# A change to a kernel

A Trainium2 kernel in raw Bass. Each change is traced through the code before it is run; then its result is given, and at the end why.

## The inputs

From the reference program:

~~~python
D_MODEL = 1024
BATCH = 1
SEQ = 512
DEPTH = 2
DEC_BATCH = 8
DEC_SEQ = 8
PAST_LEN = 4096
PAGE_SIZE = 128
CONV_WIDTH = 512
CONV_K = 3
RET_HEADS = 4
RET_DK = 128
RET_DV = 256
RET_QK_WIDTH = RET_HEADS * RET_DK
RET_V_WIDTH = RET_HEADS * RET_DV
RET_CHUNK = 128
MEM_LEN = 256
MEM_HEADS = 4
MEM_HEAD_DIM = 128
MEM_WIDTH = MEM_HEADS * MEM_HEAD_DIM
N_BRANCH = 3
D_FF = 4 * D_MODEL
ROPE_BASE = 10000.0
LN_EPS = 1e-5
GN_EPS = 1e-6
DEEPNORM_ALPHA = (2 * DEPTH) ** 0.25
DEEPNORM_BETA = (8 * DEPTH) ** -0.25
SPLITS = (CONV_WIDTH, CONV_WIDTH, CONV_WIDTH, RET_QK_WIDTH, RET_QK_WIDTH,
          RET_V_WIDTH, RET_V_WIDTH, MEM_WIDTH, N_BRANCH * D_MODEL)
IN_WIDTH = sum(SPLITS)
kernel_name = "hybrid_conv_retention_memory_deepnorm_step"
_drawn_inputs = setup_inputs
def setup_inputs(seed: int = 0) -> dict:
    key = jax.random.key(seed)
    ks = jax.random.split(key, 24)
    f32 = jnp.float32
    nrm = lambda k, shape, scale: jax.random.normal(k, shape, f32) * scale
    return {
        "x_prompt": nrm(ks[0], (BATCH, SEQ, D_MODEL), 1.0),
        "x_sample": nrm(ks[1], (DEC_BATCH, DEC_SEQ, D_MODEL), 1.0),
        "cache_mem_k": nrm(ks[2], (DEPTH, DEC_BATCH, MEM_LEN, MEM_HEADS, MEM_HEAD_DIM), 1.0),
        "cache_mem_v": nrm(ks[3], (DEPTH, DEC_BATCH, MEM_LEN, MEM_HEADS, MEM_HEAD_DIM), 1.0),
        "state_conv": nrm(ks[4], (DEPTH, DEC_BATCH, CONV_K - 1, CONV_WIDTH), 1.0),
        "state_ret": nrm(ks[5], (DEPTH, DEC_BATCH, RET_HEADS, RET_DK, RET_DV), RET_DK ** -0.5),
        "mem_prompt": nrm(ks[6], (BATCH, MEM_LEN, D_MODEL), 1.0),
        "w_in": nrm(ks[7], (DEPTH, D_MODEL, IN_WIDTH), D_MODEL ** -0.5),
        "b_gate": nrm(ks[8], (DEPTH, N_BRANCH * D_MODEL), 0.02),
        "conv_w": nrm(ks[9], (DEPTH, CONV_K, CONV_WIDTH), CONV_K ** -0.5),
        "ret_gn_g": 1.0 + nrm(ks[10], (DEPTH, RET_V_WIDTH), 0.02),
        "w_conv_out": nrm(ks[11], (DEPTH, CONV_WIDTH, D_MODEL), CONV_WIDTH ** -0.5),
        "w_ret_out": nrm(ks[12], (DEPTH, RET_V_WIDTH, D_MODEL), RET_V_WIDTH ** -0.5),
        "w_mem_out": nrm(ks[13], (DEPTH, MEM_WIDTH, D_MODEL), MEM_WIDTH ** -0.5),
        "w_out": nrm(ks[14], (DEPTH, D_MODEL, D_MODEL), DEEPNORM_BETA * D_MODEL ** -0.5),
        "w_mem_kv": nrm(ks[15], (DEPTH, D_MODEL, 2 * MEM_WIDTH), D_MODEL ** -0.5),
        "ln1_g": 1.0 + nrm(ks[16], (DEPTH, D_MODEL), 0.02),
        "ln1_b": nrm(ks[17], (DEPTH, D_MODEL), 0.02),
        "w_up": nrm(ks[18], (DEPTH, D_MODEL, D_FF), D_MODEL ** -0.5),
        "w_down": nrm(ks[19], (DEPTH, D_FF, D_MODEL), DEEPNORM_BETA * D_FF ** -0.5),
        "ln2_g": 1.0 + nrm(ks[20], (DEPTH, D_MODEL), 0.02),
        "ln2_b": nrm(ks[21], (DEPTH, D_MODEL), 0.02),
    }
def setup_inputs(seed=0):
    import zlib
    import numpy as np
    out = dict(_drawn_inputs(seed))
    spreads = {}
    factors = {'b_gate': 8.0, 'ret_gn_g': 8.0}
    for name, (base, spread) in spreads.items():
        noise = np.random.default_rng([zlib.crc32(name.encode()), seed]).standard_normal(out[name].shape)
        drawn = base * np.exp(spread * noise) if base else spread * noise
        out[name] = __import__('jax').numpy.asarray(drawn.astype(out[name].dtype))
    for name, factor in factors.items():
        out[name] = (out[name] * factor).astype(out[name].dtype)
    return out
~~~

## The kernel

This version passes the check below. Parts that the changes do not touch are left out, as marked.

~~~python
import numpy as np
import concourse.bass as bass
from concourse import mybir
F32 = mybir.dt.float32
F32R = mybir.dt.float32r
ALU = mybir.AluOpType
ACT = mybir.ActivationFunctionType
AX = mybir.AxisListType
DEPTH = 2
D = 1024
SEQ, NB, TS = 512, 8, 8
NS = NB * TS
N = NS + SEQ
HALF = N // 2
P = 128
KT = D // P
CW, H, DK, DV, ML = 512, 4, 128, 256, 256
CHUNK = 128
NCH = SEQ // CHUNK
ALPHA = (2 * DEPTH) ** 0.25
LN_EPS, GN_EPS = 1e-5, 1e-6
ATT_SCALE = P ** -0.5
RET_SCALE = DK ** -0.5
LOG_G = [float(np.log1p(-np.exp2(-5.0 - h))) for h in range(H)]
G_CHUNK = [float(np.exp(CHUNK * g)) for g in LOG_G]
G_TS = [float(np.exp(TS * g)) for g in LOG_G]
PAD = NB * (TS + 2) + SEQ + 2
C_CB, C_CC, C_CH, C_RQ, C_MQ, C_GATE = 0, 512, 1024, 1536, 4608, 5120
# ... lines 29 to 34 stand in the diff
K_SIN = K_COS + N
K_DMP = K_SIN + N
K_DMS = K_DMP + H * P
K_QDP = K_DMS + H * NS
K_QDS = K_QDP + H * P
# ... lines 40 to 47 stand in the diff
for _c in range(NCH):
    SIDE[0] += [("sc", _c), ("kv", _c)]
    SIDE[1] += [("kt", _c), ("kv", _c)]
    SIDE[2] += [("o", _c), ("ot", _c)]
    SIDE[3] += [("o", _c), ("ot", _c)]
SIDE[0] += [("sc", "s")] + [("kvs", _b) for _b in range(NB)]
SIDE[1] += [("kt", "s")] + [("kvs", _b) for _b in range(NB)]
SIDE[2] += [("oT", "s"), ("o", "s"), ("ot", "s")]
SIDE[3] += [("o", "s")]
for _h in range(H):
    for _b in (0, 1):
        SIDE[2 * (_h % 2) + _b] += [("qk", _h), ("pt", _h)] + [("pv", _h)] * (_b == 0)
SIDE[0] += [("qk", "s"), ("pt", "s")]
SIDE[1] += [("pv", "s")]
# ... lines 62 to 70 stand in the diff
def layers(nc, xT, memT, kT_cache, v_cache, conv_state, ret_state, w_in, w_conv_out, w_ret_out,
           w_mem_out, w_out, w_mem_kv, w_up, w_down, vectors, table,
           yT, kT_new, v_new, conv_new, ret_prompt, ret_sample):
    at = [(nc.sbuf_base + 31) // 32 * 32]
    def place(name, shape, dt, offset=None):
        size = 4 * int(np.prod(shape[1:]))
        if offset is None:
            offset, at[0] = at[0], at[0] + (size + 31) // 32 * 32
        return nc.alloc_sbuf_tensor_at(name, shape, dt, offset=offset)
# ... lines 80 to 84 left out
    x_hi = place("x_hi", [P, KT, N], F32R)
    x_lo = place("x_lo", [P, KT, N], F32R)
    a_bhi = here()
    b_hi = place("b_hi", [P, KT, N], F32R)
    a_blo = here()
    b_lo = place("b_lo", [P, KT, N], F32R)
# ... lines 91 to 99 left out
    S = place("S", [P, H, DV], F32, a_r + 8192)
    on = place("on", [P, H, DV], F32, a_r + 12288)
    prod = place("prod", [P, 512], F32, a_r + 16384)
    a_g = here()
# ... lines 104 to 109 left out
    def c_at(name, shape, dt, first):
        return place(name, shape, dt, a_c + 4 * first)
    qT = c_at("qT", [P, H, N], F32, 0)
    kT = c_at("kT", [P, H, N], F32, 2304)
    v = c_at("v", [P, 5, H * DV], F32, 4608)
    km = c_at("km", [P, H, ML], F32, 9728)
    vm = c_at("vm", [P, 2, CW], F32, 10752)
    s_in_c = c_at("s_in_c", [P, 2, H, DV], F32, 9728)
    mt_hi = c_at("mt_hi", [P, KT, ML], F32R, 0)
    mt_lo = c_at("mt_lo", [P, KT, ML], F32R, 2304)
    mt_raw = c_at("mt_raw", [P, KT, ML], F32, 4608)
    mq = c_at("mq", [P, H, N], F32, 0)
    cc = c_at("cc", [P, H, N], F32, 2304)
    pr = c_at("pr", [P, 2, 4, ML], F32, 4608)
    sT = c_at("sT", [P, 2, H, NS], F32, 4608)
    pT_s = c_at("pT_s", [P, 2, H, NS], F32, 5120)
    pr_s = c_at("pr_s", [P, H, ML], F32, 5632)
    pT = c_at("pT", [P, 2, SEQ], F32, 6656)
    kv_c = c_at("kv_c", [P, 2, 1024], F32, 7680)
    kv_z = c_at("kv_z", [P, 2, 1024], F32, 2304)
# ... lines 130 to 139 stand in the diff
    hist = place("hist", [P, H, NB, 2], F32)
    tail = place("tail", [P, H, 2 * (NB + 1)], F32)
    mx = place("mx", [P, 2, H], F32)
    nb = place("nb", [P, 2, H], F32)
    rs = place("rs", [P, 2, H], F32)
    ri = place("ri", [P, 2, H], F32)
    bst = place("bst", [P, H, 6], F32)
    mv = place("mv", [P, H, 2], F32)
# ... lines 148 to 157 stand in the diff
        return vec[:, i:i + 1]
    def s_in(b):
        return s_in_g[:, :, :] if b % 3 == 2 else s_in_c[:, b % 3, :, :]
    def kv_slot(i):
# ... lines 162 to 164 left out
    qb = nc.alloc_psum_tensor("qb", [P, 4, 512], F32)
    def pair(par):
        return gp[:, 2 * par:2 * par + 2, 0:HALF]
    def halves(ap):
        return ap.rearrange("p (a b) -> p a b", a=2)
    sem = nc.alloc_semaphore
# ... lines 171 to 176 left out
    side_full = [sem(f"side_full{i}") for i in range(4)]
    side_free = [sem(f"side_free{i}") for i in range(4)]
# ... lines 179 to 201 left out
    std_in = sem("std_in")
    b_ready = sem("b_ready")
    nb_ready = sem("nb_ready")
# ... lines 205 to 213 stand in the diff
    relu_in = sem("relu_in")
    hid_ready = sem("hid_ready")
    km_out, st_out, tail_out, y_out = sem("km_out"), sem("st_out"), sem("tail_out"), sem("y_out")
    def filled(eng, l, bank, tag):
        eng.wait_ge(side_full[bank], use(l, bank, tag))
    def drained(eng, l, bank, tag):
        eng.wait_ge(side_free[bank], use(l, bank, tag) + 1)
# ... lines 221 to 225 left out
    def _(sp):
        def load(l, t, slot, src):
            sp.wait_ge(split_done, l * TILES + t + 1)
            rows = src.shape[0] * src.shape[1] // P
            sp.dma_start(stage[:, slot, 0:rows * P].rearrange("p (k c) -> p k c", k=rows),
                         src.rearrange("l (k p) c -> p (l k) c", p=P)).then_inc(stage_full[slot], 16)
        def four(l, t, w, col, rows=slice(0, D)):
# ... lines 233 to 260 left out
        sp.wait_ge(km_out, 32 * DEPTH)
# ... lines 262 to 266 left out
    def _(pool):
        pool.sem_inc(split_done, RING)
        with pool.Fori(0, DEPTH * TILES // RING) as it:
            for s in range(RING):
                pool.wait_ge(tile_done, it * RING + s + 1)
                pool.wait_ge(stage_full[s], it * 16 + 16)
                pool.sem_inc(split_begun, 1)
                nc.gpsimd.tensor_scalar(w_hi[:, s, :], stage[:, s, :], 1.0, 1.0, ALU.mult, ALU.mult).then_inc(hi_done, 1)
                pool.wait_ge(hi_done, it * RING + s + 1)
                nc.gpsimd.tensor_tensor(w_lo[:, s, :], stage[:, s, :], w_hi[:, s, :].bitcast(F32),
                                        ALU.subtract).then_inc(split_done, 1)
    @block.tensor
    def _(pe):
        mm = nc.tensor.matmul
        pe.sem_inc(tile_done, RING)
# ... lines 282 to 294 left out
        def tiles_of(buf, first=None):
# ... lines 296 to 303 left out
        def take(l, bank, tag):
            pe.wait_ge(side_free[bank], use(l, bank, tag))
        def f32(out, lhsT, rhs, start=True, stop=True, shared=False):
            return mm(out, lhsT, rhs, start=start, stop=stop, **({"skip_group_check": True} if shared else {}))
# ... lines 308 to 312 left out
        with pe.Fori(0, DEPTH) as l:
# ... lines 314 to 316 left out
            with pe.Fori(0, 2) as j:
                for i in (0, 2):
                    pe.wait_ge(split_done, l * TILES + j * 4 + T_RV + i + 2 + RING)
                    for t in (1, 2, 3, 4, 0):
                        first = 0 if t == 0 else NS + (t - 1) * P
# ... lines 322 to 464 left out
            def qk(h):
                b0 = 2 * (h % 2)
                for bank in (0, 1):
# ... lines 468 to 471 left out
                    last.then_inc(side_full[b0 + bank], 1)
            def pt(h):
                b0 = 2 * (h % 2)
                pe.wait_ge(p_ready, l * 5 + h + 1)
                for m in (0, 1):
# ... lines 477 to 479 left out
                    last.then_inc(side_full[b0 + m], 1)
            def pv(h):
                b0 = 2 * (h % 2)
                drained(pe, l, b0, ("pt", h))
                drained(pe, l, b0 + 1, ("pt", h))
                for m in (0, 1):
                    last = f32(qb[:, b0, :], vm[:, m, h * P:(h + 1) * P], pT[:, m, :], start=(m == 0), stop=(m == 1))
                last.then_inc(side_full[b0], 1)
# ... lines 488 to 508 left out
            for b in range(NB):
# ... lines 510 to 517 left out
                last.then_inc(side_full[0] if b == NB - 1 else kv_used, 1)
            conv(10)
            drained(pe, l, 0, ("qk", "s"))
            for bank in (2, 3):
# ... lines 522 to 525 left out
                last.then_inc(side_full[bank], 1)
# ... lines 527 to 532 left out
            last.then_inc(side_full[0], 1)
            conv(12)
            drained(pe, l, 0, ("pt", "s"))
            take(l, 1, ("pv", "s"))
            for b in range(NB):
# ... lines 538 to 546 left out
                last.then_inc(side_full[1] if b == NB - 1 else kv_used, 1)
            conv(14, 15)
            with pe.Fori(0, 2) as j:
                for i in range(4):
                    product(l, j * 8 + T_AM + 16 + i, j * 4 + (T_AM + 16 + i) // 2, i, *X)
# ... lines 552 to 594 stand in the diff
        act_fn = nc.scalar.activation
        act.dma_start(table_sb[:, :], table).then_inc(table_in, 16)
        act.dma_start(r[:, :, :], xT.rearrange("(k p) n -> p k n", p=P)).then_inc(x_in, 16)
        def free_pair(ins, i):
            ins.then_inc(pair_free[i % 2], 1)
        def gate_tile(l, t, i, br, tile):
            tile_is_done(act, l, t)
            ins = act_fn(halves(gate[:, i, :]), pair(i % 2), ACT.Sigmoid, bias=vcol(V_BG + br * KT + tile))
            free_pair(ins, i)
        act.wait_ge(table_in, 16)
        with act.Fori(0, DEPTH) as l:
# ... lines 606 to 609 left out
            for i in range(8):
                tile_is_done(act, l, T_RQK + i)
                act.wait_ge(rot_done, l * 8 + i + 1)
                act_fn(halves(rot[:, i % 2, 0, :]), pair(i % 2), ACT.Copy)
                act_fn(halves(rot[0:64, i % 2, 1, :]), gp[64:128, 2 * (i % 2):2 * (i % 2) + 2, 0:HALF], ACT.Copy)
                act_fn(halves(rot[64:128, i % 2, 1, :]), gp[0:64, 2 * (i % 2):2 * (i % 2) + 2, 0:HALF],
                       ACT.Copy).then_inc(rot_in, 1)
                act.wait_ge(rot_in, l * 8 + i + 1)
                act.sem_inc(pair_free[i % 2], 1)
# ... lines 619 to 623 left out
            for i in range(4):
                cols = slice(i * 2 * P, (i + 1) * 2 * P)
                act.wait_ge(values_done, l * 4 + i + 1)
                act_fn(v[:, 1:5, cols], gp[:, 0:2, :].rearrange("p a (b c) -> p (a b) c", b=2), ACT.Copy).then_inc(v_ready, 1)
                act.wait_ge(v_ready, l * 8 + 2 * i + 1)
                act.sem_inc(pair_free[0], 1)
                tile_is_done(act, l, T_RV + 2 * i + 1)
                act_fn(v[:, 0, cols], gp[:, 2, 0:2 * P], ACT.Copy).then_inc(v_ready, 1)
                act.wait_ge(v_ready, l * 8 + 2 * i + 2)
                act.sem_inc(pair_free[1], 1)
            def sigmoid(i):
# ... lines 635 to 637 left out
                act_fn(halves(tmp[:, i % 2, :]), pair(i % 2), ACT.Sigmoid).then_inc(sig_in, 1)
            def root(c, p):
                act.wait_ge(var_in, l * 5 + c + 1)
                act_fn(sd[0:p, :], ve[0:p, :], ACT.Sqrt).then_inc(std_in, 1)
            act.wait_ge(vec_in, l * 16 + 16)
            act.wait_ge(rot_done, l * 8 + 8 + 2)
            for c in range(NCH):
# ... lines 645 to 647 left out
                for bank in (2, 3):
                    filled(act, l, bank, ("ot", c))
                    act_fn(oT[:, 4 * (bank - 2):4 * (bank - 1), NS + c * P:NS + (c + 1) * P],
                           qb[:, bank, :].rearrange("p (a b) -> p a b", a=4), ACT.Copy).then_inc(oT_ready, 1)
                    act.wait_ge(oT_ready, l * 8 + 2 * c + bank - 1)
                    act.sem_inc(side_free[bank], 1)
            drained(act, l, 0, ("kv", NCH - 1))
            drained(act, l, 1, ("kv", NCH - 1))
# ... lines 656 to 658 left out
            for b in range(NB):
                if b == 4:
                    gate_tile(l, T_RO + 1, 1, 1, 1)
                drained(act, l, 0, ("kvs", b))
                drained(act, l, 1, ("kvs", b))
# ... lines 664 to 671 left out
            drained(act, l, 1, ("kvs", NB - 1))
            drained(act, l, 2, ("oT", "s"))
# ... lines 674 to 681 left out
            for i in range(4):
                tile_is_done(act, l, T_KV + i)
                act_fn(km[:, i, :], gp[:, 2 * (i % 2), 0:ML], ACT.Copy).then_inc(km_ready, 1)
                act.wait_ge(km_ready, l * 8 + i + 1)
                act.sem_inc(pair_free[i % 2], 1)
            for i in (0, 2):
                tile_is_done(act, l, T_KV + 5 + i)
                for m in range(2):
                    act_fn(vm[:, m, i * P:(i + 2) * P], gp[:, 2 * m, 0:2 * P], ACT.Copy).then_inc(km_ready, 1)
                    act.wait_ge(km_ready, l * 8 + 4 + i + m + 1)
                    act.sem_inc(pair_free[m], 1)
            act.dma_start(kT_new[bass.ds(l, 1), :, :, :].rearrange("l p h m -> (l p) h m"), km[:, :, :]).then_inc(km_out, 16)
            act.dma_start(v_new[bass.ds(l, 1), :, :].rearrange("l (m p) c -> p (l m) c", p=P), vm[:, :, :]).then_inc(km_out, 16)
            for t0, buf, s in ((T_MQ, mq, mq_ready), (T_CC, cc, cc_in)):
                for i in range(4):
                    tile_is_done(act, l, t0 + i)
                    act_fn(halves(buf[:, i, :]), pair(i % 2), ACT.Copy).then_inc(s, 1)
                    act.wait_ge(s, l * 4 + i + 1)
                    act.sem_inc(pair_free[i % 2], 1)
# ... lines 701 to 719 left out
            def exps(n, banks, width, p, out):
                act.wait_ge(nb_ready, l * 5 + n + 1)
                for t in range(4):
                    ins = act_fn(out[0:p, t, :], qb[0:p, banks[t // 2], (t % 2) * ML:(t % 2 + 1) * ML], ACT.Exp,
                                 bias=nb[0:p, n % 2, t:t + 1], scale=ATT_SCALE, accum_out=rs[0:p, n % 2, t:t + 1])
                    if t % 2:
                        ins.then_inc(side_free[banks[t // 2]], 1)
# ... lines 727 to 729 left out
            def transposed(h):
                b0 = 2 * (h % 2)
                for m in range(2):
# ... lines 733 to 735 left out
                    act_fn(pT[:, m, :], qb[:, b0 + m, :], ACT.Copy).then_inc(side_free[b0 + m], 1)
# ... lines 737 to 758 left out
            filled(act, l, 0, ("pt", "s"))
            act_fn(pT_s[:, :, :, :].rearrange("p a b c -> p (a b c)"), qb[:, 0, :], ACT.Copy).then_inc(side_free[0], 1)
            for i in range(2 * KV_RING + 3, 2 * NB):
                cache_next(i)
            act.wait_ge(km_out, l * 32 + 32)
            act.wait_ge(tail_out, l * 16 + 16)
            for j in range(2):
                for i in range(4):
                    if i == 0:
# ... lines 768 to 785 stand in the diff
                    act_fn(x_hi[:, k, :], r[:, k, :], ACT.Identity, bias=vcol(b + k)).then_inc(xh_in, 1)
                for k in range(KT):
                    act.wait_ge(x_ready, l * 16 + 8 * x + 8 + k + 1)
                    ins = act_fn(r[:, k, :], r[:, k, :], ACT.Identity, bias=vcol(b + k))
                    if x == 0:
                        ins.then_inc(act_step, 1)
                        act.wait_ge(act_step, k + 1)
                        ins = act_fn(r[:, k, :], r[:, k, :], ACT.Copy, scale=ALPHA)
                    ins.then_inc(r_ready, 1)
            act.sem_clear(act_step)
            norm(0)
            with act.Fori(0, 4) as g:
                for i in range(8):
                    tile_is_done(act, l, g * 16 + T_FF + i)
                    act.wait_ge(hid_ready, l * 32 + g * 8 + i + 1)
                    act_fn(halves(relu[:, i % 2, :]), pair(i % 2), ACT.Relu).then_inc(relu_in, 1)
                    act.wait_ge(relu_in, l * 32 + g * 8 + i + 1)
                    act.sem_inc(pair_free[i % 2], 1)
# ... lines 804 to 806 left out
    def _(dve):
        vec_ = nc.vector
        steps = [0]
        def link(ins):
            steps[0] += 1
            ins.then_inc(dve_step, 1)
            dve.wait_ge(dve_step, steps[0])
# ... lines 814 to 816 left out
        for i in range(2):
            dve.sem_inc(pair_free[i], 1)
        for i in range(4):
            dve.sem_inc(side_free[i], 1)
        dve.sem_inc(rot_done, 2)
        dve.sem_inc(hid_ready, 2)
# ... lines 823 to 827 left out
        with dve.Fori(0, DEPTH) as l:
            dve.sem_clear(dve_step)
            steps[0] = 0
            for i in range(8):
# ... lines 832 to 835 left out
                vec_.tensor_tensor(dst, rot[:, i % 2, 0, :], rot[:, i % 2, 1, :], ALU.add).then_inc(rot_done, 1)
            def swish(i):
                dve.wait_ge(sig_in, l * 8 + i + 1)
                vec_.scalar_tensor_tensor(halves(sil[:, i, :]), pair(i % 2), vcol(V_GN + i), halves(tmp[:, i % 2, :]),
                                          ALU.mult, ALU.mult).then_inc(pair_free[i % 2], 1)
            dve.wait_ge(vec_in, l * 16 + 16)
            def group_norm(c, p, between=lambda: None):
                for h in range(H):
                    if h % 2 == 0:
                        filled(dve, l, 2 + h // 2, ("o", c))
                    ins = vec_.bn_stats(bst[0:p, h, :], qb[0:p, 2 + h // 2, (h % 2) * DV:(h % 2 + 1) * DV])
                link(ins)
                for h in range(H):
                    ins = vec_.bn_aggr(mv[0:p, h, :], bst[0:p, h, :])
                link(ins)
                vec_.tensor_scalar(ve[0:p, :], mv[0:p, :, 1], GN_EPS, None, ALU.add).then_inc(var_in, 1)
# ... lines 852 to 855 left out
                for h in range(H):
                    ins = vec_.tensor_scalar(on[0:p, h, :], qb[0:p, 2 + h // 2, (h % 2) * DV:(h % 2 + 1) * DV],
                                             mv[0:p, h, 0:1], rstd[0:p, h:h + 1], ALU.subtract, ALU.mult)
                    if h % 2:
                        ins.then_inc(side_free[2 + h // 2], 1)
            link(vec_.memset(S[:, :, :], 0.0))
            for c in range(NCH):
# ... lines 863 to 866 left out
                vec_.tensor_tensor(sc[:, :, :], qb[:, 0, :].rearrange("p (a b) -> p a b", a=H),
                                   const3(K_DMP, H, P), ALU.mult).then_inc(side_free[0], 1)
                filled(dve, l, 1, ("kt", c))
                vec_.tensor_tensor(kn[:, :].rearrange("p (a b) -> p a b", a=H), qb[:, 1, :].rearrange("p (a b) -> p a b", a=H),
                                   const3(K_KDP, H, 1).to_broadcast([P, H, P]), ALU.mult).then_inc(side_free[1], 1)
                swish(2 * c)
                def state():
                    for bank in (0, 1):
                        filled(dve, l, bank, ("kv", c))
                        for h in (2 * bank, 2 * bank + 1):
                            ins = vec_.scalar_tensor_tensor(S[:, h, :], S[:, h, :], G_CHUNK[h],
                                                            qb[:, bank, (h % 2) * DV:(h % 2 + 1) * DV], ALU.mult, ALU.add)
                        ins.then_inc(side_free[bank], 1)
                group_norm(c, P, between=state)
                swish(2 * c + 1)
                drained(dve, l, 1, ("kv", c))
            def gated(k):
# ... lines 884 to 888 left out
                split(b_hi[:, k, NS:N], b_lo[:, k, NS:N], t).then_inc(b_ready, 1)
            link(vec_.tensor_tensor(qd[:, :, 0:NS], qT[:, :, 0:NS], const3(K_QDS, H, NS), ALU.mult))
            filled(dve, l, 0, ("sc", "s"))
            vec_.tensor_tensor(sc[0:NS, :, 0:NS], qb[0:NS, 0, 0:H * NS].rearrange("p (a b) -> p a b", a=H),
                               const3(K_DMS, H, NS, NS), ALU.mult).then_inc(side_free[0], 1)
# ... lines 894 to 897 left out
            for b in range(NB):
# ... lines 899 to 903 left out
                if b >= 1:
                    state_of = b - 1
                    for bank in (0, 1):
                        filled(dve, l, bank, ("kvs", state_of))
                        for h in (2 * bank, 2 * bank + 1):
                            s = s_in(state_of)[:, h, :]
                            ins = vec_.scalar_tensor_tensor(s, s, G_TS[h], qb[:, bank, (h % 2) * DV:(h % 2 + 1) * DV],
# ... lines 911 to 913 left out
            for bank in (0, 1):
                filled(dve, l, bank, ("kvs", NB - 1))
                for h in (2 * bank, 2 * bank + 1):
                    s = s_in(NB - 1)[:, h, :]
                    ins = vec_.scalar_tensor_tensor(s, s, G_TS[h], qb[:, bank, (h % 2) * DV:(h % 2 + 1) * DV],
# ... lines 919 to 933 left out
            for j in range(2):
                for i in range(4):
                    tile_is_done(dve, l, T_RO + 8 * j + 4 + i)
                    vec_.tensor_tensor(halves(r[:, 4 * j + i, :]), pair(i % 2), halves(gate[:, i, :]),
                                       ALU.mult).then_inc(pair_free[i % 2], 1)
            dve.wait_ge(hist_in, l * 16 + 16)
            for i in range(4):
# ... lines 941 to 952 left out
                vec_.tensor_tensor(upr[:, 2 + HALF - NS:2 + SEQ], gp[:, b0 + 1, 0:HALF], c3[:, HALF:N],
                                   ALU.mult).then_inc(pair_free[i % 2], 1)
# ... lines 955 to 957 left out
                for w in range(3):
                    wc = vcol(V_CONV + 4 * w + i)
                    for dst, src in ((c3[:, 0:NS].rearrange("p (b t) -> p b t", b=NB), us[:, :, w:w + TS]),
                                     (c3[:, NS:N], upr[:, w:w + SEQ])):
                        if w == 0:
                            ins = vec_.tensor_scalar(dst, src, wc, None, ALU.mult)
                        else:
                            ins = vec_.scalar_tensor_tensor(dst, src, wc, dst, ALU.mult, ALU.add)
                    link(ins)
            for i in range(4):
                tile_is_done(dve, l, T_CB + i)
                vec_.tensor_tensor(halves(cc[:, i, :]), pair(i % 2), halves(cc[:, i, :]), ALU.mult).then_inc(pair_free[i % 2], 1)
                dve.wait_ge(pair_free[i % 2], l * (TILES // 2) + (T_CB + i) // 2 + 2)
                split(b_hi[:, i, :], b_lo[:, i, :], cc[:, i, :]).then_inc(z_ready, 1)
            def maxima(n, view, p):
                link(vec_.reduce_max(mx[0:p, n % 2, :], view, axis=AX.X))
                vec_.tensor_scalar(nb[0:p, n % 2, :], mx[0:p, n % 2, :], -ATT_SCALE, None, ALU.mult).then_inc(nb_ready, 1)
            def scores(b0, p):
                return qb[0:p, b0:b0 + 2, :].rearrange("p a (b c) -> p (a b) c", b=2)
            def normalise(n, buf, p):
                link(vec_.reciprocal(ri[0:p, n % 2, :], rs[0:p, n % 2, :]))
                for t in range(4):
                    ins = vec_.tensor_scalar(buf[0:p, t, :], buf[0:p, t, :], ri[0:p, n % 2, t:t + 1], None, ALU.mult)
                ins.then_inc(p_ready, 1)
# ... lines 982 to 985 left out
            def head_norm(h):
                for bank in (0, 1):
                    drained(dve, l, 2 * (h % 2) + bank, ("qk", h))
                normalise(h, pr[:, h % 2, :, :], P)
            def head_out(h):
# ... lines 991 to 993 left out
                vec_.tensor_tensor(b_lo[:, 4 + h, NS:N], qb[:, b0, :], b_hi[:, 4 + h, NS:N].bitcast(F32),
                                   ALU.subtract).then_inc(side_free[b0], 1)
            def branch_out(br, n):
                t, m, i = T_AM + 16 * br + 4 + n // 4 * 8 + n % 4, n, n % 4
                tile_is_done(dve, l, t)
                vec_.tensor_tensor(halves(tmp[:, i % 2, :]), pair(i % 2), halves(gate[:, i, :]),
                                   ALU.mult).then_inc(pair_free[i % 2], 1)
# ... lines 1001 to 1020 left out
            filled(dve, l, 0, ("qk", "s"))
            vec_.tensor_copy(sT[:, :, :, :].rearrange("p a b c -> p (a b c)"), qb[:, 0, :]).then_inc(side_free[0], 1)
            filled(dve, l, 2, ("sn", "s"))
            filled(dve, l, 3, ("sn", "s"))
            maxima(4, scores(2, NS), NS)
            drained(dve, l, 2, ("sn", "s"))
            drained(dve, l, 3, ("sn", "s"))
# ... lines 1028 to 1030 left out
            filled(dve, l, 1, ("pv", "s"))
            o4 = qb[:, 1, 0:H * NS].rearrange("p (a b) -> p a b", a=H)
            link(vec_.tensor_copy(b_hi[:, 4:8, 0:NS], o4))
            vec_.tensor_tensor(b_lo[:, 4:8, 0:NS], o4, b_hi[:, 4:8, 0:NS].bitcast(F32), ALU.subtract).then_inc(side_free[1], 1)
            branch_out(0, 6)
# ... lines 1036 to 1043 stand in the diff
                vec_.scalar_tensor_tensor(halves(r[:, m, :]), halves(x_hi[:, m, :].bitcast(F32)), ALPHA, pair(m % 2),
# ... lines 1045 to 1081 stand in the diff
            def group(g, first_step, last):
                n = [0]
                def glink(ins):
                    n[0] += 1
                    ins.then_inc(dve_step, 1)
                    dve.wait_ge(dve_step, first_step + n[0])
                for i in range(8):
                    dve.wait_ge(relu_in, l * 32 + g * 8 + i + 1)
                    t = relu[:, i % 2, :]
                    glink(vec_.tensor_tensor(t, t, t, ALU.mult))
                    glink(vec_.tensor_copy(b_hi[:, i, :], t))
                    vec_.tensor_tensor(b_lo[:, i, :], t, b_hi[:, i, :].bitcast(F32), ALU.subtract).then_inc(hid_ready, 1)
                dve.wait_ge(r_ready, l * 16 + 8)
                for m in range(KT):
                    tile_is_done(dve, l, g * 16 + T_FF + 8 + m)
# ... lines 1097 to 1114 stand in the diff
def state_loads(slot):
    return len(range(slot, NB, 3))
def kv_loads(slot):
    return len(range(slot, 2 * NB, KV_RING))
def shape_table():
    t = np.zeros((P, K_ALL), np.float32)
    pos = np.concatenate([np.tile(4096 + np.arange(TS), NB), np.arange(SEQ)]).astype(np.float32)
    inv = (10000.0 ** (-np.arange(64, dtype=np.float64) / 64)).astype(np.float32)
    ang = (pos[None, :] * inv[:, None]).astype(np.float32).astype(np.float64)
    t[:, K_COS:K_COS + N] = np.concatenate([np.cos(ang)] * 2)
    t[:, K_SIN:K_SIN + N] = np.concatenate([-np.sin(ang), np.sin(ang)])
# ... lines 1126 to 1132 left out
    t[:, K_QDP:K_QDP + H * P] = np.exp((np.arange(P)[None] + 1.0) * g[:, None]).reshape(1, -1)
    t[:, K_QDS:K_QDS + H * NS] = np.exp((np.arange(NS)[None] % TS + 1.0) * g[:, None]).reshape(1, -1)
    t[:, K_KDP:K_KDP + H] = np.exp((CHUNK - 1.0 - np.arange(P))[:, None] * g[None]) * RET_SCALE
    kd = np.exp((TS - 1.0 - np.arange(NS) % TS)[:, None, None] * g[None, None]) * RET_SCALE
# ... lines 1137 to 1143 stand in the diff
    from concourse.bass_utils import run_bass_kernel_spmd
    a = {k: np.asarray(x) for k, x in inputs.items()}
    c = np.ascontiguousarray
    def columns(x):
        return x.reshape(DEPTH, -1, P).transpose(0, 2, 1)
    ins = {
        "xT": c(np.concatenate([a["x_sample"].reshape(NS, D), a["x_prompt"].reshape(SEQ, D)]).T),
        "memT": c(a["mem_prompt"].reshape(ML, D).T),
# ... lines 1152 to 1156 left out
    for w in ("w_in", "w_conv_out", "w_ret_out", "w_mem_out", "w_out", "w_mem_kv", "w_up", "w_down"):
        ins[w] = c(a[w])
    ins["vectors"] = c(np.concatenate(
        [columns(a["b_gate"]), columns(a["ret_gn_g"]), columns(a["conv_w"].reshape(DEPTH, -1)), columns(a["ln1_g"]),
         columns(a["ln1_b"]), columns(a["ln2_g"]), columns(a["ln2_b"])], axis=2))
    ins["table"] = shape_table()
# ... lines 1163 to 1177 left out
~~~

## The check

Each version is built for the chip and then run in the instruction-level simulator with its race detector on. The run must end, and the outputs must be finite and agree with the reference within bounds. A version can fail by a data race, a semaphore race, a deadlock, NaN or inf, wrong values, a read of memory that it has not written, or a refusal by the build. The simulator fills memory that was never written with NaN and refuses most reads of bytes that still belong to an earlier tile.

## Change 1, to the kernel above

~~~diff
--- before.py
+++ after.py
@@ -29,6 +29,7 @@
 T_RQK, T_RV, T_RG, T_RO, T_KV, T_MQ, T_CC, T_CH, T_CB = 0, 8, 16, 24, 40, 48, 52, 56, 60
 T_AM, T_WO, T_FF, TILES = 64, 96, 104, 168
 KV_RING = 5
+SHIFT_TILES = 3
 RING = 4
 PIECE = KT * P
 K_COS = 0
@@ -40,8 +41,8 @@
 K_KDP = K_QDS + H * NS
 K_KDS = K_KDP + H
 K_ID = K_KDS + H * NB
-K_ONE = K_ID + P
-K_ALL = K_ONE + 1
+K_MEAN = K_ID + P
+K_ALL = K_MEAN + P
 V_BG, V_GN, V_CONV, V_LG1, V_LB1, V_LG2, V_LB2 = 0, 24, 32, 44, 52, 60, 68
 V_ALL = 76
 SIDE = [[], [], [], []]
@@ -62,9 +63,9 @@
 SIDE[2] += [("sn", "s")]
 SIDE[3] += [("sn", "s")]
 for _x in range(2):
-    SIDE[0] += [("sum", _x)]
-    SIDE[1] += [("mean", _x), ("rstd", _x)]
-    SIDE[2] += [("mean", _x), ("rstd", _x)]
+    SIDE[0] += [("shift", _x), ("mean", _x)]
+    SIDE[1] += [("shift", _x), ("mean", _x)]
+    SIDE[2] += [("sq", _x)]
     SIDE[3] += [("sq", _x)]
 def use(l, bank, tag):
     return l * len(SIDE[bank]) + SIDE[bank].index(tag) + 1
@@ -130,10 +131,11 @@
     kv_g = place("kv_g", [P, 1024], F32, a_g + 16 * N)
     m_hi = c_at("m_hi", [P, KT, N], F32R, 0)
     m_lo = c_at("m_lo", [P, KT, N], F32R, 4608)
-    sq = c_at("sq", [P, KT, N], F32, 0)
     relu = c_at("relu", [P, 2, N], F32, 0)
-    racc = c_at("racc", [P, N], F32, 9728)
-    row = c_at("row", [P, N], F32, 10304)
+    shift = c_at("shift", [P, N], F32, 9728)
+    racc, dacc, sqacc, var, inv = (place(n, [P, N], F32, a_g + 4 * N * i)
+                                   for i, n in enumerate(("racc", "dacc", "sqacc", "var", "inv")))
+    sq = place("sq", [P, 2, N], F32, a_g + 20 * N)
     table_sb = place("table_sb", [P, K_ALL], F32)
     vec = place("vec", [P, V_ALL], F32)
     tmp = place("tmp", [P, 2, N], F32)
@@ -148,10 +150,10 @@
     ve = place("ve", [P, H], F32)
     sd = place("sd", [P, H], F32)
     rstd = place("rstd", [P, H], F32)
-    st = place("st", [P, 4, 5], F32)
+    warm = place("warm", [P, 1], F32)
     assert at[0] <= nc.sbuf_usable_end, (at[0], nc.sbuf_usable_end)
     ident = table_sb[:, K_ID:K_ID + P]
-    ones = table_sb[:, K_ONE:K_ONE + 1]
+    per_d = table_sb[:, K_MEAN:K_MEAN + P]
     def const3(first, a, b, p=P):
         return table_sb[0:p, first:first + a * b].rearrange("p (a b) -> p a b", a=a)
     def vcol(i):
@@ -205,9 +207,13 @@
     p_ready = sem("p_ready")
     m_ready = sem("m_ready")
     sum_ready = sem("sum_ready")
+    shift_in = sem("shift_in")
     d_ready = sem("d_ready")
     sq_ready = sem("sq_ready")
-    lvar_in, lstd_in, lrs_ready = sem("lvar_in"), sem("lstd_in"), sem("lrs_ready")
+    sq_added = sem("sq_added")
+    rest_in = sem("rest_in")
+    lvar_in, lstd_in = sem("lvar_in"), sem("lstd_in")
+    centred = sem("centred")
     y1_ready = sem("y1_ready")
     xh_in = sem("xh_in")
     r_ready = sem("r_ready")
@@ -552,43 +558,41 @@
                 drained(pe, l, 1, ("pv", "s"))
                 for i in range(4):
                     product(l, j * 8 + T_AM + 20 + i, j * 4 + (T_AM + 20 + i) // 2, i, *Y, nk=4)
+            def average(tag, banks, *parts):
+                for n, (wait, rows) in enumerate(parts):
+                    wait()
+                    for half, bank in enumerate(banks):
+                        if n == 0:
+                            take(l, bank, tag)
+                        last = f32(qb[:, bank, 0:HALF], per_d, rows[:, half * HALF:(half + 1) * HALF],
+                                   start=(n == 0), stop=(n == len(parts) - 1))
+                        if n == len(parts) - 1:
+                            last.then_inc(side_full[bank], 1)
+            def norm_shift(x):
+                average(("shift", x), (0, 1), (lambda: pe.wait_ge(sum_ready, l * 4 + 2 * x + 1), racc))
+            def norm_stats(x):
+                average(("mean", x), (0, 1), (lambda: pe.wait_ge(sum_ready, l * 4 + 2 * x + 2), dacc),
+                        (lambda: pe.wait_ge(d_ready, l * 16 + 8 * x + 8), r[:, KT - 1, :]))
+                average(("sq", x), (2, 3), (lambda: pe.wait_ge(sq_added, l * 12 + 6 * x + 6), sqacc),
+                        (lambda: pe.wait_ge(sq_ready, l * 16 + 8 * x + 8), sq[:, (KT - 1) % 2, :]))
             for i in range(8):
+                if i == SHIFT_TILES + 1:
+                    norm_shift(0)
                 product(l, T_WO + i, (T_WO + i) // 2, i, *M,
                         wait_k=(lambda k: pe.wait_ge(m_ready, l * 8 + k + 1)) if i == 0 else None)
-            def norm_stats(x):
-                first = [0, 128, 256, 384, 448]
-                pe.wait_ge(sum_ready, l * 2 + x + 1)
-                take(l, 0, ("sum", x))
-                for t in range(5):
-                    last = f32(qb[:, 0, t:t + 1], racc[:, first[t]:first[t] + P], ones)
-                last.then_inc(side_full[0], 1)
-                def spread(tag, col):
-                    take(l, 1, tag)
-                    for t in range(4):
-                        last = f32(qb[:, 1, t * P:(t + 1) * P], st[:, col, t:t + 1].to_broadcast([P, P]), ident)
-                    last.then_inc(side_full[1], 1)
-                    take(l, 2, tag)
-                    f32(qb[:, 2, 0:NS], st[:, col, 4:5].to_broadcast([P, P]),
-                        ident[:, P - NS:P]).then_inc(side_full[2], 1)
-                drained(pe, l, 0, ("sum", x))
-                spread(("mean", x), 0)
-                take(l, 3, ("sq", x))
-                for k in range(KT):
-                    pe.wait_ge(sq_ready, l * 16 + 8 * x + k + 1)
-                    for t in range(5):
-                        last = f32(qb[:, 3, t:t + 1], sq[:, k, first[t]:first[t] + P], ones,
-                                   start=(k == 0 and t == 0), stop=(k == KT - 1 and t == 4), shared=True)
-                last.then_inc(side_full[3], 1)
-                pe.wait_ge(lrs_ready, l * 2 + x + 1)
-                spread(("rstd", x), 3)
             norm_stats(0)
-            with pe.Fori(0, 4) as g:
+            def mlp(g, last):
                 for i in range(8):
                     product(l, g * 16 + T_FF + i, g * 8 + (T_FF + i) // 2, i, *X,
                             wait_k=(lambda k: pe.wait_ge(x_ready, l * 16 + 8 + k + 1)) if i == 0 else None)
                 for i in range(8):
+                    if last and i == SHIFT_TILES + 1:
+                        norm_shift(1)
                     product(l, g * 16 + T_FF + 8 + i, g * 8 + (T_FF + 8 + i) // 2, i, *B,
                             wait_k=(lambda k: pe.wait_ge(hid_ready, l * 32 + g * 8 + k + 1 + 2)) if i == 0 else None)
+            with pe.Fori(0, 3) as g:
+                mlp(g, False)
+            mlp(3, True)
             norm_stats(1)
     @block.scalar
     def _(act):
@@ -768,18 +772,24 @@
                         act.wait_ge(pair_free[1], l * (TILES // 2) + (T_AM + 8 + 8 * j + 7) // 2 + 2)
                     gate_tile(l, T_AM + 16 + 8 * j + i, i, 2, 4 * j + i)
             def norm(x):
-                def spread(tag):
-                    filled(act, l, 1, tag)
-                    act_fn(row[:, 0:SEQ], qb[:, 1, :], ACT.Copy).then_inc(side_free[1], 1)
-                    filled(act, l, 2, tag)
-                    act_fn(row[:, SEQ:N], qb[:, 2, 0:NS], ACT.Copy).then_inc(side_free[2], 1)
-                spread(("mean", x))
+                for bank in (0, 1):
+                    filled(act, l, bank, ("shift", x))
+                act_fn(halves(shift[:, :]), qb[:, 0:2, 0:HALF], ACT.Copy, scale=KT / SHIFT_TILES).then_inc(shift_in, 1)
+                act.wait_ge(shift_in, l * 2 + x + 1)
+                for bank in (0, 1):
+                    act.sem_inc(side_free[bank], 1)
                 for k in range(KT):
                     act.wait_ge(d_ready, l * 16 + 8 * x + k + 1)
-                    act_fn(sq[:, k, :], r[:, k, :], ACT.Square).then_inc(sq_ready, 1)
+                    if k >= 2:
+                        act.wait_ge(sq_added, l * 12 + 6 * x + max(1, k - 2))
+                    act_fn(sq[:, k % 2, :], r[:, k, :], ACT.Square).then_inc(sq_ready, 1)
+                    if k == KT - 2:
+                        act_fn(warm[:, :], per_d[:, 0:1], ACT.Sqrt)
+                for bank in (0, 1):
+                    filled(act, l, bank, ("mean", x))
+                act_fn(halves(shift[:, :]), qb[:, 0:2, 0:HALF], ACT.Square).then_inc(rest_in, 1)
                 act.wait_ge(lvar_in, l * 2 + x + 1)
-                act_fn(st[:, 2, :], st[:, 1, :], ACT.Sqrt).then_inc(lstd_in, 1)
-                spread(("rstd", x))
+                act_fn(var[:, :], var[:, :], ACT.Sqrt).then_inc(lstd_in, 1)
                 b = (V_LB1, V_LB2)[x]
                 for k in range(KT):
                     act.wait_ge(y1_ready, l * 16 + 8 * x + k + 1)
@@ -1036,8 +1046,54 @@
             branch_out(0, 7)
             for n in range(KT):
                 branch_out(1, n)
-            dve.wait_ge(km_out, l * 32 + 32)
             dve.wait_ge(m_ready, l * 8 + 8)
+            def statistics(x, m, link):
+                d0, s0, q0 = l * 16 + 8 * x, l * 4 + 2 * x, l * 12 + 6 * x
+                def centre(k):
+                    vec_.tensor_tensor(r[:, k, :], r[:, k, :], shift[:, :], ALU.subtract).then_inc(d_ready, 1)
+                def add(k):
+                    dve.wait_ge(d_ready, d0 + k + 1)
+                    ins = vec_.tensor_tensor(dacc[:, :], dacc[:, :], r[:, k, :], ALU.add)
+                    if k == KT - 2:
+                        ins.then_inc(sum_ready, 1)
+                    else:
+                        link(ins)
+                def add_square(k):
+                    dve.wait_ge(sq_ready, d0 + k + 1)
+                    if k > 1:
+                        dve.wait_ge(sq_added, q0 + k - 1)
+                    vec_.tensor_tensor(sqacc[:, :], sq[:, 0, :] if k == 1 else sqacc[:, :], sq[:, k % 2, :],
+                                       ALU.add).then_inc(sq_added, 1)
+                if m == 1:
+                    link(vec_.tensor_tensor(racc[:, :], r[:, 0, :], r[:, 1, :], ALU.add))
+                elif m == 2:
+                    vec_.tensor_tensor(racc[:, :], racc[:, :], r[:, 2, :], ALU.add).then_inc(sum_ready, 1)
+                elif m == 3:
+                    dve.wait_ge(shift_in, l * 2 + x + 1)
+                    dve.wait_ge(sum_ready, s0 + 1)
+                    for k in range(SHIFT_TILES):
+                        centre(k)
+                    link(vec_.scalar_tensor_tensor(dacc[:, :], shift[:, :], -float(SHIFT_TILES), racc[:, :],
+                                                   ALU.mult, ALU.add))
+                elif m == 4:
+                    centre(3)
+                    centre(4)
+                    add(3)
+                    add(4)
+                    add_square(1)
+                elif m == 5:
+                    centre(5)
+                    add_square(2)
+                    add(5)
+                    add_square(3)
+                    add_square(4)
+                elif m == 6:
+                    centre(6)
+                    add_square(5)
+                    add(6)
+                    add_square(6)
+                elif m == 7:
+                    centre(7)
             for m in range(KT):
                 t = T_WO + m
                 tile_is_done(dve, l, t)
@@ -1045,37 +1101,42 @@
                                           ALU.mult, ALU.add).then_inc(pair_free[m % 2], 1)
                 dve.wait_ge(pair_free[m % 2], l * (TILES // 2) + t // 2 + 2)
                 link(vec_.scalar_tensor_tensor(r[:, m, :], x_lo[:, m, :].bitcast(F32), ALPHA, r[:, m, :], ALU.mult, ALU.add))
-                if m == 0:
-                    link(vec_.tensor_copy(racc[:, :], r[:, 0, :]))
-                elif m < KT - 1:
-                    link(vec_.tensor_tensor(racc[:, :], racc[:, :], r[:, m, :], ALU.add))
-                else:
-                    vec_.tensor_tensor(racc[:, :], racc[:, :], r[:, m, :], ALU.add).then_inc(sum_ready, 1)
+                statistics(0, m, link)
             def norm(x):
-                filled(dve, l, 0, ("sum", x))
-                vec_.tensor_scalar(st[:, 0, :], qb[:, 0, 0:5], -1.0 / D, None, ALU.mult).then_inc(side_free[0], 1)
-                drained(dve, l, 1, ("mean", x))
-                drained(dve, l, 2, ("mean", x))
-                for k in range(KT):
-                    vec_.tensor_tensor(r[:, k, :], r[:, k, :], row[:, :], ALU.add).then_inc(d_ready, 1)
-                filled(dve, l, 3, ("sq", x))
-                link(vec_.tensor_scalar(st[:, 1, :], qb[:, 3, 0:5], 1.0 / D, LN_EPS, ALU.mult, ALU.add))
-                dve.sem_inc(side_free[3], 1)
-                dve.sem_inc(lvar_in, 1)
+                rest = qb[:, 0:2, 0:HALF]
+                def centre(k):
+                    ins = vec_.tensor_tensor(halves(r[:, k, :]), halves(r[:, k, :]), rest, ALU.subtract)
+                    ins.then_inc(centred, 1)
+                for bank in (0, 1):
+                    filled(dve, l, bank, ("mean", x))
+                dve.wait_ge(sq_ready, l * 16 + 8 * x + 8)
+                dve.wait_ge(rest_in, l * 2 + x + 1)
+                centre(0)
+                for bank in (2, 3):
+                    filled(dve, l, bank, ("sq", x))
+                vec_.scalar_tensor_tensor(halves(var[:, :]), qb[:, 2:4, 0:HALF], LN_EPS, halves(shift[:, :]),
+                                          ALU.add, ALU.subtract).then_inc(lvar_in, 1)
+                dve.wait_ge(lvar_in, l * 2 + x + 1)
+                for bank in (2, 3):
+                    dve.sem_inc(side_free[bank], 1)
+                centre(1)
                 dve.wait_ge(lstd_in, l * 2 + x + 1)
-                vec_.reciprocal(st[:, 3, :], st[:, 2, :]).then_inc(lrs_ready, 1)
-                drained(dve, l, 1, ("rstd", x))
-                drained(dve, l, 2, ("rstd", x))
+                link(vec_.reciprocal(inv[:, :], var[:, :]))
                 g, b = ((V_LG1, V_LB1), (V_LG2, V_LB2))[x]
                 def low(k):
                     dve.wait_ge(xh_in, l * 16 + 8 * x + k + 1)
                     vec_.scalar_tensor_tensor(x_lo[:, k, :], r[:, k, :], vcol(b + k), x_hi[:, k, :].bitcast(F32),
                                               ALU.add, ALU.subtract).then_inc(x_ready, 1)
                 for k in range(KT):
-                    vec_.scalar_tensor_tensor(r[:, k, :], r[:, k, :], vcol(g + k), row[:, :], ALU.mult,
+                    if k >= 2:
+                        centre(k)
+                    dve.wait_ge(centred, l * 16 + 8 * x + k + 1)
+                    vec_.scalar_tensor_tensor(r[:, k, :], r[:, k, :], vcol(g + k), inv[:, :], ALU.mult,
                                               ALU.mult).then_inc(y1_ready, 1)
                     if k:
                         low(k - 1)
+                for bank in (0, 1):
+                    dve.sem_inc(side_free[bank], 1)
                 low(KT - 1)
             norm(0)
             base = steps[0]
@@ -1097,18 +1158,13 @@
                     vec_.tensor_tensor(halves(r[:, m, :]), halves(r[:, m, :]), pair(m % 2), ALU.add).then_inc(pair_free[m % 2], 1)
                     if last:
                         dve.wait_ge(pair_free[m % 2], l * (TILES // 2) + g * 8 + (T_FF + 8 + m) // 2 + 2)
-                        if m == 0:
-                            glink(vec_.tensor_copy(racc[:, :], r[:, 0, :]))
-                        elif m < KT - 1:
-                            glink(vec_.tensor_tensor(racc[:, :], racc[:, :], r[:, m, :], ALU.add))
-                        else:
-                            vec_.tensor_tensor(racc[:, :], racc[:, :], r[:, m, :], ALU.add).then_inc(sum_ready, 1)
+                        statistics(1, m, glink)
                 return n[0]
             with dve.Fori(0, 3) as g:
                 per = group(g, g * 16 + base, False)
                 assert per == 16
-            group(3, base + 3 * per, True)
-            steps[0] = base + 3 * per + per + KT - 1
+            n_last = group(3, base + 3 * per, True)
+            steps[0] = base + 3 * per + n_last
             norm(1)
             dve.wait_ge(x_ready, l * 16 + 24)
     block_cm.__exit__(None, None, None)
@@ -1137,7 +1193,7 @@
     own = (np.arange(NS)[:, None] // TS == np.arange(NB)[None])[:, :, None]
     t[:NS, K_KDS:K_KDS + H * NB] = (kd * own).reshape(NS, -1)
     t[:, K_ID:K_ID + P] = np.eye(P)
-    t[:, K_ONE] = 1.0
+    t[:, K_MEAN:K_MEAN + P] = 1.0 / D
     return t
 def kernel(**inputs):
     import concourse.bacc as bacc
~~~

### Trace

1. Hunks in order.
- Constants: `SHIFT_TILES = 3`; table column `K_ONE` becomes `K_MEAN`, P columns of 1/D.
- `SIDE`: per norm, banks 0 and 1 get `shift`, `mean`; banks 2 and 3 get `sq`.
- Buffers: `shift` at c float 9728; `racc, dacc, sqacc, var, inv` at `a_g + 4*N*i`; two-slot `sq` at `a_g + 20*N`; `warm` replaces `st`.
- Semaphores: `shift_in`, `sq_added`, `rest_in`, `centred` added, `lrs_ready` gone.
- PE: `average`, `norm_shift`, `norm_stats`; `Fori(0, 4)` becomes `Fori(0, 3)` plus `mlp(3, True)`.
- ACT `norm`: shift copy, squares, `warm`, mean squared, root.
- DVE: `km_out` wait removed, `statistics` added, `norm` rewritten, step count from `n_last`.
- Table: 1/D columns.

2. The arithmetic. `racc` is r0+r1+r2, and PE multiplies by 1/1024. ACT scales by 8/3, so shift = sum/384, the mean of the first 384 features. `dacc` starts as racc - 3*shift, then takes add(3), add(4), add(5), add(6), giving centred tiles 0..6. PE adds `r[:, KT - 1, :]`, tile 7. `sqacc` starts as sq0+sq1 and takes 2..6; PE adds `sq[:, 1, :]`, tile 7. Then var = E[d²] + eps - rest², and y = (d - rest)*g*inv. This is layer norm. All 128 columns of `per_d` are alike, so every output partition gets the same sum. The cancellation is only against rest², small once a partial mean is removed.

3. Bank counts, for bank 0. `use` gives index+1. DVE seeds `side_free` with 1, and each earlier use adds one. `take(shift,0)` needs ("pt","s") drained, which the ACT `pT_s` copy does. ACT frees shift after `act.wait_ge(shift_in, ...)`; DVE frees mean after its loop. For x=1, `take(shift,1)` needs that mean release. Bank 1 follows ("pv","s"), freed by DVE's `b_lo` write. Banks 2 and 3 follow ("sn","s"), freed in `exps`, and DVE frees `sq` after waiting on `lvar_in`. Each use has one full and one free increment per bank: the `then_inc` stands at the last part, once per bank. The two writers of `side_free[0]` are ordered, because mean can only be filled after shift was freed.

4. Can PE, ACT and DVE lock around the shift? PE calls `norm_shift(0)` at i == 4, after product 3. It waits `sum_ready >= 4l+1`, raised by DVE at m == 2, which needs only tiles 0..2. ACT has left its gate tiles by then, since those precede T_WO on PE. DVE at m == 3 waits tile 3, already issued, then `shift_in`. Product 4 comes later and needs pair 0, released by DVE at m == 2. For x=1 ACT leaves its relu loop after FF tile 7 of g=3, before PE reaches the B products' tile 4. No cycle.

5. Square ring, x=0, l=0. ACT k=0,1 need `d_ready` 1,2 from m=3. At m=4 DVE runs centre(3), centre(4), the adds, then add_square(1), waiting `sq_ready >= 2`; `sq_added` becomes 1. ACT k=2 overwrites slot 0 and waits 1: sq0 was read by add_square(1). k=3 overwrites slot 1 and waits 1: same reader. k=4 waits 2, the reader of sq2. k=5 waits 3, k=6 waits 4, k=7 waits 5. At m=5, add_square(2), (3), (4) need squares 2, 3, 4, whose centred tiles are up to 4: present. At m=6, add_square(5) uses centre(5) from m=5, and add_square(6) uses centre(6), issued earlier in that branch. k=7 needs centre(7) at m=7. Six increments per norm match `l * 12 + 6 * x + 6`. Slots 0 and 1 for x=1 are rewritten only after DVE raised new `d_ready` values, and DVE had already passed `filled(dve, l, bank, ("sq", x))`, hence PE's read of sq7.

6. Same-engine hazards on DVE. The Trainium skill says the drain does not make a read after write safe, so each needs a wait. racc at m=1 is linked; m=2's result is awaited by `dve.wait_ge(sum_ready, s0 + 1)`. dacc's start is linked. Each `add(k)` waits `d_ready` d0+k+1, and its dacc predecessor is linked; add(6) signals PE instead. sqacc waits `sq_added` q0+k-1. r[m] is complete through `link` (x=0) or `pair_free` (x=1). In `norm`, y1(k) waits `centred` k+1, and `inv` is linked. Closed.

7. In-place centring against readers of r. centre(0) in `norm` overwrites r[0], which ACT squared; DVE waits `sq_ready` 8. r[7] is read by PE in the mean group; `filled` of mean covers it. ACT overwrites `shift` with rest² after mean is full; PE had waited `d_ready` 8, so every centre and the earlier dacc start have finished reading shift. DVE reads rest² after `rest_in`.

8. PSUM collisions. ACT reads banks 0 and 1 for rest², and DVE reads the same banks in centre(0). DVE waits `rest_in` first, so the reads do not overlap. PE writes banks 2 and 3 meanwhile, which are different banks. DVE reads 2:4 after both are full. The release of 0 and 1 follows `centred` +8, the last read. The mean group stays open over a wait on `d_ready`, but PE issues nothing else into qb then. HALF = 288 columns fits one bank.

9. Operand legality. `scalar_tensor_tensor` for var has one PSUM tensor and one SBUF tensor; centre likewise. Each read of `qb[:, 0:2, 0:HALF]` spans two banks, as the pair reads do. `ACT.Copy` with a float scale is used with ALPHA too. `warm` reads `per_d[:, 0:1]` from the table, loaded under `table_in`; 1/1024 is positive.

10. The removed DVE `km_out` wait. It protected km, at c float 9728, from the old racc. racc no longer lies there; `shift` does, written by ACT, which executes `act.wait_ge(km_out, l * 32 + 32)` before the gate loop. PE's reads of km precede the shift matmuls on its in-order queue. shift covers floats 9728..10303, while m_hi and m_lo end at 9216, so the T_WO products still running are untouched.

11. The a_g area. gate rows 0..3 fill 0..9216 bytes, kv_g is 9216..13312, `sq` ends at 28N = 16128. racc is first written after DVE's last `branch_out` read of gate and after `m_ready`. kv_g's last PE reads precede ("pv","s"), which DVE awaited. What follows kv_g, and the extent of this area, stands in lines 104 to 109, left out; whether bytes 13312..16128 are free cannot be read. Next-layer ACT writes follow its `y1_ready` waits, which cover inv's last read.

12. Step counts. `n_last` = 16 plus links at m=1, m=3, two at m=4, one at m=5, which is 21, and `steps[0]` takes that value. The loop of three keeps `per == 16`. PE's g=3 copy passes the same index expressions with an integer. `sum_ready` rises twice per norm, 4 per layer, matching `l * 4 + 2 * x`.

13. Space grows by 508 bytes of table less the smaller `warm`; the total cannot be formed from printed lines.

14. Weighing: no wait is unmatched and no printed access is unordered. The riskiest new access is ACT's rewrite of `shift` with rest²; it is closed by PE's `d_ready` 8 wait before mean fills. The residual doubt is the unseen extent after `a_g + 13312`. The forecast is a pass.

Verdict before the run: it passes the check (chance of passing: 83 in 100).

### Result

The version passed the check.

## Why change 1 passed

A near version failed with a data race:

~~~text
PsumBankConflict: PSUM bank conflict (core 0): DVE READ(qb) and the earlier Activation READ(qb) both use PSUM bank 4, partitions 0-31, and nothing orders them: the earlier instruction is Activation instruction #174 and engine DVE is only synchronized with Activation instructions through #173.
Prior Instruction I-8584 : ACT Activation wait:S[side_full1]>=R[Activation_tmp_8581] out=[dt.float32@shift_94_set:[[576, 128], [1, 576]]] in=[dt.float32@qb_set:[[2048, 128], [512, 2], [1, 288]], 0, 1, 0] func=ActivationFunctionType.Square  update:S[rest_in]++1
[cut]
~~~

From that version to this one:

~~~diff
--- before.py
+++ after.py
@@ -1111,8 +1111,8 @@
                     filled(dve, l, bank, ("mean", x))
                 dve.wait_ge(sq_ready, l * 16 + 8 * x + 8)
+                dve.wait_ge(rest_in, l * 2 + x + 1)
                 centre(0)
                 for bank in (2, 3):
                     filled(dve, l, bank, ("sq", x))
-                dve.wait_ge(rest_in, l * 2 + x + 1)
                 vec_.scalar_tensor_tensor(halves(var[:, :]), qb[:, 2:4, 0:HALF], LN_EPS, halves(shift[:, :]),
                                           ALU.add, ALU.subtract).then_inc(lvar_in, 1)
~~~

The place where the near version broke is the end of each norm. ACT squares the remaining mean out of two PSUM banks, `act_fn(halves(shift[:, :]), qb[:, 0:2, 0:HALF], ACT.Square).then_inc(rest_in, 1)`, while DVE's `centre` reads the same `qb[:, 0:2, 0:HALF]` as `rest`. Both engines are released by the same `side_full` increments of the ("mean", x) group, so those waits do not order the two readers. In this version `dve.wait_ge(rest_in, l * 2 + x + 1)` stands before `centre(0)`, so DVE starts only after ACT's read is complete.

The near version had that wait after `centre(0)`, ahead of the `var` instruction. It still protected the read of `shift`, but not the bank. Its message names this pair: a DVE read of `qb` and the earlier Activation Square that updates `rest_in`, on PSUM bank 4, with DVE synchronized only through Activation instruction #173 while the Square is #174.

The deciding rule comes from the message and from the Trainium skill's PSUM page: two engines on one bank and quadrant collide even when both only read. On a chip that page measured `PSUM_COLLISION` and mostly wrong data for colliding reads. This kernel was not run on a chip.

The trace in hindsight. The forecast was right. Step 8 decided it: it named ACT and DVE on banks 0 and 1 and closed the pair with `rest_in`, which is the pair the near version's message reports. Step 14 instead ranks the rewrite of `shift` as riskiest; that is closed too, by PE's `d_ready` wait.

One statement is false: step 12 says that `steps[0]` takes the value 21. The code sets `steps[0] = base + 3 * per + n_last`, so 21 is only the last group's share, on top of `base` and 48. The slip does not change the forecast, since the code's own sum is the right one. Recounted: `n_last` is 16 + 1 + 1 + 2 + 1 = 21; `sq` spans bytes 11520 to 16128 after `a_g`; `sq_added` rises 6 per norm.

Step 3 rests partly on left-out lines for who calls `exps` on banks 2 and 3. Step 11 leaves the extent after `kv_g` open and step 13 the space total; the pass settles both for the checker.

To carry over. When a change lets two engines read the same PSUM banks after one fill, check that the second reader waits for the first's completion before its first read of those banks, not merely before it uses the first's result; the skill counts a read against a read as a collision.
